# A float32r tile with two small start-up matmuls, and the SBUF scalar and semaphore given up to make room for it

A Trainium2 kernel in raw Bass, reviewed for correctness before it was run.

## The reference

~~~python
import jax, jax.numpy as jnp
from jax import lax
import numpy as np
import math
D_MODEL = 1024
BATCH = 1
SEQ = 1024
DEPTH = 2
N_HEADS = D_MODEL // 128
QK_NOPE_DIM = 64
QK_ROPE_DIM = 32
QK_HEAD_DIM = QK_NOPE_DIM + QK_ROPE_DIM
V_HEAD_DIM = 64
ATTN_WIDTH = N_HEADS * V_HEAD_DIM
Q_LORA_RANK = D_MODEL // 4
KV_LORA_RANK = D_MODEL // 4
ROPE_THETA = 10000.0
Q_BLOCK = 128
FOURIER_WIDTH = D_MODEL // 2
FOURIER_GROUP_DIM = 128
N_FOURIER_GROUPS = FOURIER_WIDTH // FOURIER_GROUP_DIM
N_BRANCHES = 2
NORM_EPS = 1e-6
IN_WIDTH = (Q_LORA_RANK + KV_LORA_RANK + QK_ROPE_DIM + ATTN_WIDTH
            + 2 * FOURIER_WIDTH + N_BRANCHES * D_MODEL)
def _rms_norm(x, g):
    xf = x.astype(jnp.float32)
    y = xf * lax.rsqrt(jnp.mean(xf * xf, axis=-1, keepdims=True) + NORM_EPS)
    return (y * g.astype(jnp.float32)).astype(x.dtype)
def _rope_tables(seq_len, dtype):
    half = QK_ROPE_DIM // 2
    inv_freq = ROPE_THETA ** (-jnp.arange(half, dtype=jnp.float32) / half)
    pos = jnp.arange(seq_len, dtype=jnp.float32)
    ang = pos[:, None] * inv_freq[None, :]
    return jnp.cos(ang).astype(dtype), jnp.sin(ang).astype(dtype)
def _apply_rope(x, cos, sin):
    half = QK_ROPE_DIM // 2
    x1, x2 = x[..., :half], x[..., half:]
    c, s = cos[:, None, :], sin[:, None, :]
    return jnp.concatenate([x1 * c - x2 * s, x2 * c + x1 * s], axis=-1)
def _split_in(p):
    sizes = [Q_LORA_RANK, KV_LORA_RANK, QK_ROPE_DIM, ATTN_WIDTH,
             FOURIER_WIDTH, FOURIER_WIDTH, D_MODEL]
    idx = []
    acc = 0
    for s in sizes:
        acc += s
        idx.append(acc)
    return jnp.split(p, idx, axis=-1)
def _bidirectional_attention(q, k, v):
    b, h, s, dk = q.shape
    nb = s // Q_BLOCK
    scale = QK_HEAD_DIM ** -0.5
    qb = q.reshape(b, h, nb, Q_BLOCK, dk).transpose(2, 0, 1, 3, 4)
    def one_block(q_blk):
        sc = jnp.einsum('bhqd,bhkd->bhqk', q_blk, k).astype(jnp.float32) * scale
        p = jax.nn.softmax(sc, axis=-1)
        return jnp.einsum('bhqk,bhkd->bhqd', p.astype(v.dtype), v)
    o = lax.map(one_block, qb)
    return o.transpose(1, 2, 0, 3, 4).reshape(b, h, s, V_HEAD_DIM)
def _mla_branch(c_q, c_kv, k_pe, q_latent_g, kv_latent_g, w_uq, w_ukv,
                q_head_g, k_head_g, cos, sin):
    b, s, _ = c_q.shape
    q = (_rms_norm(c_q, q_latent_g) @ w_uq).reshape(b, s, N_HEADS, QK_HEAD_DIM)
    kv = (_rms_norm(c_kv, kv_latent_g) @ w_ukv).reshape(b, s, N_HEADS, QK_NOPE_DIM + V_HEAD_DIM)
    k_nope, v = kv[..., :QK_NOPE_DIM], kv[..., QK_NOPE_DIM:]
    k_pe_h = jnp.broadcast_to(k_pe[:, :, None, :], (b, s, N_HEADS, QK_ROPE_DIM))
    k = jnp.concatenate([k_nope, k_pe_h], axis=-1)
    q = _rms_norm(q, q_head_g)
    k = _rms_norm(k, k_head_g)
    q = jnp.concatenate([q[..., :QK_NOPE_DIM], _apply_rope(q[..., QK_NOPE_DIM:], cos, sin)], axis=-1)
    k = jnp.concatenate([k[..., :QK_NOPE_DIM], _apply_rope(k[..., QK_NOPE_DIM:], cos, sin)], axis=-1)
    o = _bidirectional_attention(q.transpose(0, 2, 1, 3), k.transpose(0, 2, 1, 3),
                                 v.transpose(0, 2, 1, 3))
    return o.transpose(0, 2, 1, 3).reshape(b, s, ATTN_WIDTH)
def _fourier_branch(u):
    b, s, _ = u.shape
    ug = u.astype(jnp.float32).reshape(b, s, N_FOURIER_GROUPS, FOURIER_GROUP_DIM)
    f = jnp.real(jnp.fft.fft2(ug, axes=(1, 3), norm='ortho'))
    return f.reshape(b, s, FOURIER_WIDTH).astype(u.dtype)
def first_inputs(seed: int = 0) -> dict:
    key = jax.random.key(seed)
    ks = jax.random.split(key, 14)
    L, D = DEPTH, D_MODEL
    def nrm(k, shape, fan_in):
        return jax.random.normal(k, shape, jnp.float32) * fan_in ** -0.5
    def gain(k, shape):
        return 1.0 + 0.05 * jax.random.normal(k, shape, jnp.float32)
    return {
        "x": jax.random.normal(ks[0], (BATCH, SEQ, D), jnp.float32),
        "norm_g": gain(ks[1], (L, D)),
        "w_in": nrm(ks[2], (L, D, IN_WIDTH), D),
        "q_latent_g": gain(ks[3], (L, Q_LORA_RANK)),
        "kv_latent_g": gain(ks[4], (L, KV_LORA_RANK)),
        "w_uq": nrm(ks[5], (L, Q_LORA_RANK, N_HEADS * QK_HEAD_DIM), Q_LORA_RANK),
        "w_ukv": nrm(ks[6], (L, KV_LORA_RANK, N_HEADS * (QK_NOPE_DIM + V_HEAD_DIM)), KV_LORA_RANK),
        "q_head_g": gain(ks[7], (L, QK_HEAD_DIM)),
        "k_head_g": gain(ks[8], (L, QK_HEAD_DIM)),
        "w_attn_proj": nrm(ks[9], (L, ATTN_WIDTH, D), ATTN_WIDTH),
        "w_fourier_proj": nrm(ks[10], (L, FOURIER_WIDTH, D), FOURIER_WIDTH),
        "b_merge": 0.1 * jax.random.normal(ks[11], (L, N_BRANCHES, D), jnp.float32),
        "w_out": nrm(ks[12], (L, D, D), D) * (2 * DEPTH) ** -0.5,
    }
def first_block(x, norm_g, w_in, q_latent_g, kv_latent_g, w_uq, w_ukv, q_head_g,
              k_head_g, w_attn_proj, w_fourier_proj, b_merge, w_out):
    _, s, _ = x.shape
    cos, sin = _rope_tables(s, x.dtype)
    for l in range(DEPTH):
        h = _rms_norm(x, norm_g[l])
        p = h @ w_in[l]
        c_q, c_kv, k_pe, z_a, u_f, z_f, g_a, g_f = _split_in(p)
        o_a = _mla_branch(c_q, c_kv, k_pe, q_latent_g[l], kv_latent_g[l], w_uq[l], w_ukv[l],
                          q_head_g[l], k_head_g[l], cos, sin)
        y_a = (o_a * jax.nn.silu(z_a)) @ w_attn_proj[l]
        y_f = (_fourier_branch(u_f) * jax.nn.silu(z_f)) @ w_fourier_proj[l]
        m = (jax.nn.sigmoid(g_a + b_merge[l, 0]) * y_a
             + jax.nn.sigmoid(g_f + b_merge[l, 1]) * y_f)
        x = x + m @ w_out[l]
    return x
DEPTH_2 = 1
D_MIX = D_MODEL
ATT_HEADS = 8
ATT_HEAD_DIM = 64
ATT_WIDTH = ATT_HEADS * ATT_HEAD_DIM
KV_LATENT = 128
IDX_HEADS = 8
IDX_DIM = 32
TOPK_MAX = 256
SSM_WIDTH = D_MIX - ATT_WIDTH
GROUP_CH = 16
N_GROUPS = SSM_WIDTH // GROUP_CH
STATE = 64
DT_MIN = 0.001
DT_MAX = 0.1
LN_EPS = 1e-5
RMS_EPS = 1e-6
DEEPNORM_ALPHA = (2 * DEPTH_2) ** 0.25
DEEPNORM_BETA = (8 * DEPTH_2) ** -0.25
SPLITS = (ATT_WIDTH, KV_LATENT, IDX_HEADS * IDX_DIM, IDX_DIM, IDX_HEADS, ATT_WIDTH, SSM_WIDTH, SSM_WIDTH)
D_IN = sum(SPLITS)
def _split_points():
    pts, acc = [], 0
    for s in SPLITS[:-1]:
        acc += s
        pts.append(acc)
    return pts
def layer_norm(x, g, b):
    xf = x.astype(jnp.float32)
    mu = jnp.mean(xf, axis=-1, keepdims=True)
    var = jnp.mean(jnp.square(xf - mu), axis=-1, keepdims=True)
    y = (xf - mu) * lax.rsqrt(var + LN_EPS) * g.astype(jnp.float32) + b.astype(jnp.float32)
    return y.astype(x.dtype)
def rms_norm(x, g):
    xf = x.astype(jnp.float32)
    y = xf * lax.rsqrt(jnp.mean(jnp.square(xf), axis=-1, keepdims=True) + RMS_EPS)
    return y * g.astype(jnp.float32)
def dsa_attention(q, c_kv, q_idx, k_idx, w_idx, kv_g, w_uk, w_uv):
    bsz, seq, _ = q.shape
    n_sel = min(TOPK_MAX, seq // 4)
    n_blk = seq // Q_BLOCK
    c = rms_norm(c_kv, kv_g)
    qh = q.reshape(bsz, seq, ATT_HEADS, ATT_HEAD_DIM)
    q_lat = jnp.einsum('bshd,hcd->bshc', qh, w_uk).astype(jnp.float32) * (ATT_HEAD_DIM ** -0.5)
    qi = q_idx.reshape(bsz, seq, IDX_HEADS, IDX_DIM).astype(jnp.float32) * (IDX_DIM ** -0.5)
    ki = k_idx.astype(jnp.float32)
    wi = w_idx.astype(jnp.float32) * (IDX_HEADS ** -0.5)
    key_pos = jnp.arange(seq, dtype=jnp.int32)
    neg = jnp.finfo(jnp.float32).min
    def to_blocks(a):
        return jnp.moveaxis(a.reshape(bsz, n_blk, Q_BLOCK, *a.shape[2:]), 1, 0)
    def block(args):
        blk, ql_b, qi_b, wi_b = args
        q_pos = blk * Q_BLOCK + jnp.arange(Q_BLOCK, dtype=jnp.int32)
        causal = key_pos[None, :] <= q_pos[:, None]
        idx_logits = jnp.einsum('bthd,bsd->bths', qi_b, ki)
        index_score = jnp.einsum('bths,bth->bts', jax.nn.relu(idx_logits), wi_b)
        index_score = jnp.where(causal[None], index_score, neg)
        _, sel = lax.top_k(index_score, n_sel)
        valid = sel <= q_pos[None, :, None]
        c_sel = jax.vmap(lambda cb, ib: cb[ib])(c, sel)
        s = jnp.einsum('bthc,btkc->bthk', ql_b, c_sel)
        s = jnp.where(valid[:, :, None, :], s, neg)
        p = jax.nn.softmax(s, axis=-1)
        return jnp.einsum('bthk,btkc->bthc', p, c_sel)
    o_lat = lax.map(block, (jnp.arange(n_blk, dtype=jnp.int32), to_blocks(q_lat), to_blocks(qi), to_blocks(wi)))
    o_lat = jnp.moveaxis(o_lat, 0, 1).reshape(bsz, seq, ATT_HEADS, KV_LATENT)
    out = jnp.einsum('bshc,hcd->bshd', o_lat.astype(w_uv.dtype), w_uv)
    return out.reshape(bsz, seq, ATT_WIDTH).astype(q.dtype)
def _ssm_combine(e_i, e_j):
    a_i, b_i = e_i
    a_j, b_j = e_j
    return a_j * a_i, a_j * b_i + b_j
def s5_branch(u, log_dt, a_re, a_im, b_re, b_im, c_re, c_im, d_skip, w_glu, b_glu):
    bsz, seq, _ = u.shape
    f32 = jnp.float32
    u32 = u.astype(f32).reshape(bsz, seq, N_GROUPS, GROUP_CH)
    lam = lax.complex(a_re.astype(f32), a_im.astype(f32))
    dt = jnp.exp(log_dt.astype(f32))[:, None]
    a_bar = jnp.exp(lam * dt)
    b_bar = ((a_bar - 1.0) / lam)[..., None] * lax.complex(b_re.astype(f32), b_im.astype(f32))
    c_mat = lax.complex(c_re.astype(f32), c_im.astype(f32))
    bu = jnp.einsum('bsgc,gpc->bsgp', u32.astype(jnp.complex64), b_bar)
    a_seq = jnp.broadcast_to(a_bar[None, None], (1, seq, N_GROUPS, STATE))
    _, states = lax.associative_scan(_ssm_combine, (a_seq, bu), axis=1)
    y = jnp.einsum('bsgp,gcp->bsgc', states, c_mat).real + d_skip.astype(f32) * u32
    y = jax.nn.gelu(y.reshape(bsz, seq, SSM_WIDTH))
    h = jnp.einsum('bsc,ce->bse', y, w_glu.astype(f32)) + b_glu.astype(f32)
    val, gate = jnp.split(h, 2, axis=-1)
    return (val * jax.nn.sigmoid(gate)).astype(u.dtype)
def hybrid_layer(x, w_in, kv_g, w_uk, w_uv, log_dt, a_re, a_im, b_re, b_im, c_re, c_im, d_skip, w_glu, b_glu, w_out, ln_g, ln_b):
    proj = jnp.einsum('bsd,de->bse', x, w_in)
    q, c_kv, q_idx, k_idx, w_idx, gate_a, u, gate_s = jnp.split(proj, _split_points(), axis=-1)
    att = dsa_attention(q, c_kv, q_idx, k_idx, w_idx, kv_g, w_uk, w_uv)
    ssm = s5_branch(u, log_dt, a_re, a_im, b_re, b_im, c_re, c_im, d_skip, w_glu, b_glu)
    mixed = jnp.concatenate([att * jax.nn.silu(gate_a), ssm * jax.nn.silu(gate_s)], axis=-1)
    y = jnp.einsum('bse,ed->bsd', mixed, w_out)
    return layer_norm(DEEPNORM_ALPHA * x + y, ln_g, ln_b)
def second_inputs(seed: int = 0) -> dict:
    key = jax.random.key(seed)
    ks = jax.random.split(key, 19)
    f = jnp.float32
    L = DEPTH_2
    nrm = jax.random.normal
    x = nrm(ks[0], (BATCH, SEQ, D_MODEL), f)
    w_in = nrm(ks[1], (L, D_MODEL, D_IN), f) * (D_MODEL ** -0.5)
    kv_norm_g = 1.0 + 0.1 * nrm(ks[2], (L, KV_LATENT), f)
    w_uk = nrm(ks[3], (L, ATT_HEADS, KV_LATENT, ATT_HEAD_DIM), f) * (KV_LATENT ** -0.5)
    w_uv = nrm(ks[4], (L, ATT_HEADS, KV_LATENT, ATT_HEAD_DIM), f) * (KV_LATENT ** -0.5) * DEEPNORM_BETA
    log_dt = jax.random.uniform(ks[5], (L, N_GROUPS), f, minval=math.log(DT_MIN), maxval=math.log(DT_MAX))
    n = jnp.arange(STATE, dtype=f)
    a_re = -0.5 + 0.01 * nrm(ks[6], (L, N_GROUPS, STATE), f)
    a_im = jnp.pi * n + 0.01 * nrm(ks[7], (L, N_GROUPS, STATE), f)
    b_re = nrm(ks[8], (L, N_GROUPS, STATE, GROUP_CH), f) * ((2 * GROUP_CH) ** -0.5)
    b_im = nrm(ks[9], (L, N_GROUPS, STATE, GROUP_CH), f) * ((2 * GROUP_CH) ** -0.5)
    c_re = nrm(ks[10], (L, N_GROUPS, GROUP_CH, STATE), f) * ((2 * STATE) ** -0.5)
    c_im = nrm(ks[11], (L, N_GROUPS, GROUP_CH, STATE), f) * ((2 * STATE) ** -0.5)
    d_skip = nrm(ks[12], (L, N_GROUPS, GROUP_CH), f)
    w_glu = nrm(ks[13], (L, SSM_WIDTH, 2 * SSM_WIDTH), f) * (SSM_WIDTH ** -0.5)
    b_glu = 0.01 * nrm(ks[14], (L, 2 * SSM_WIDTH), f)
    w_out = nrm(ks[15], (L, D_MIX, D_MODEL), f) * (D_MIX ** -0.5) * DEEPNORM_BETA
    ln_g = 1.0 + 0.1 * nrm(ks[16], (L, D_MODEL), f)
    ln_b = 0.01 * nrm(ks[17], (L, D_MODEL), f)
    return {'x': x, 'w_in': w_in, 'kv_norm_g': kv_norm_g, 'w_uk': w_uk, 'w_uv': w_uv,
            'log_dt': log_dt, 'a_re': a_re, 'a_im': a_im, 'b_re': b_re, 'b_im': b_im,
            'c_re': c_re, 'c_im': c_im, 'd_skip': d_skip, 'w_glu': w_glu, 'b_glu': b_glu,
            'w_out': w_out, 'ln_g': ln_g, 'ln_b': ln_b}
def second_block(x, w_in, kv_norm_g, w_uk, w_uv, log_dt, a_re, a_im, b_re, b_im, c_re, c_im, d_skip, w_glu, b_glu, w_out, ln_g, ln_b):
    h = x
    for l in range(DEPTH_2):
        h = hybrid_layer(h, w_in[l], kv_norm_g[l], w_uk[l], w_uv[l], log_dt[l], a_re[l], a_im[l],
                         b_re[l], b_im[l], c_re[l], c_im[l], d_skip[l], w_glu[l], b_glu[l],
                         w_out[l], ln_g[l], ln_b[l])
    return h
def setup_inputs(seed=0):
    out = dict(first_inputs(seed))
    for name, value in second_inputs(seed + 1).items():
        if name != "x":
            out[name + "_2"] = value
    return out
def reference(
    x, norm_g, w_in, q_latent_g, kv_latent_g, w_uq, w_ukv, q_head_g, k_head_g, w_attn_proj,
    w_fourier_proj, b_merge, w_out, w_in_2, kv_norm_g_2, w_uk_2, w_uv_2, log_dt_2, a_re_2,
    a_im_2, b_re_2, b_im_2, c_re_2, c_im_2, d_skip_2, w_glu_2, b_glu_2, w_out_2, ln_g_2, ln_b_2,
):
    x = first_block(
        x, norm_g, w_in, q_latent_g, kv_latent_g, w_uq, w_ukv, q_head_g, k_head_g, w_attn_proj,
        w_fourier_proj, b_merge, w_out,
    )
    return second_block(
        x, w_in_2, kv_norm_g_2, w_uk_2, w_uv_2, log_dt_2, a_re_2, a_im_2, b_re_2, b_im_2,
        c_re_2, c_im_2, d_skip_2, w_glu_2, b_glu_2, w_out_2, ln_g_2, ln_b_2,
    )
_drawn_inputs = setup_inputs
def setup_inputs(seed=0):
    import zlib
    import numpy as np
    out = dict(_drawn_inputs(seed))
    spreads = {}
    factors = {'norm_g': 4.479,
     'q_latent_g': 8.0,
     'kv_latent_g': 8.0,
     'w_uq': 3.597,
     'w_ukv': 3.25,
     'q_head_g': 8.0,
     'k_head_g': 8.0,
     'w_attn_proj': 3.245,
     'b_merge': 8.0,
     'kv_norm_g_2': 8.0,
     'w_uk_2': 3.288,
     'w_uv_2': 2.678,
     'log_dt_2': 64.0,
     'a_re_2': 64.0,
     'a_im_2': 64.0,
     'b_re_2': 64.0,
     'b_im_2': 64.0,
     'c_re_2': 64.0,
     'c_im_2': 64.0,
     'b_glu_2': 64.0,
     'ln_b_2': 5.699}
    for name, (base, spread) in spreads.items():
        noise = np.random.default_rng([zlib.crc32(name.encode()), seed]).standard_normal(out[name].shape)
        drawn = base * np.exp(spread * noise) if base else spread * noise
        out[name] = __import__('jax').numpy.asarray(drawn.astype(out[name].dtype))
    for name, factor in factors.items():
        out[name] = (out[name] * factor).astype(out[name].dtype)
    return out
~~~

## The kernel before

This version passed the check below.

Parts that the change does not touch are left out, as marked.

~~~python
from contextlib import ExitStack
import numpy as np
import concourse.bass as bass
from concourse import mybir
ALU = mybir.AluOpType
ACT = mybir.ActivationFunctionType
AX = mybir.AxisListType
F32 = mybir.dt.float32
P = 128
S = 1024
D = 1024
NT = S // P
KD = D // P
L = 2
H = 8
QL = KVL = 256
NOPE, ROPE, VD = 64, 32, 64
QK = NOPE + ROPE
HR = ROPE // 2
AW = H * VD
FW = 512
FG = FW // P
HF = S // 2 + 1
EPS = 1e-6
C_PE, C_ZA, C_U, C_ZF = 512, 544, 1056, 1568
C_GA, C_GF = 2080, 3104
UNITS = H * NT
N_ROWS = KD + 4 + 2 * KD
ROUND = [1 + 2 * NT, 2 * NT, 8, NT, 4 * NT, NT + 1, 9, NT, 8, 8, 8 * KD, 2 * NT]
FIXED = [UNITS // 2, 0, UNITS // 2, 0, UNITS, UNITS, H, 4 * H]
BANK_USES = [sum((n + 7 - b) // 8 for n in ROUND) + FIXED[b] for b in range(8)]
CHUNKS = [(3, "c"), (1, "u"), (2, "up"), (1, "dft"), (1, "za"), (1, "zf")]
CHUNKS += [(4, f"gate{m}") for m in range(KD)] + [(1, "out0"), (1, "out1")]
W_SLOTS = 2
C_COLS = QL + KVL + ROPE
W_DMAS = [sum(n for n, _ in CHUNKS[s::W_SLOTS]) for s in range(W_SLOTS)]
W_TAKES = [sum(n > 0 for n, _ in CHUNKS[s::W_SLOTS]) for s in range(W_SLOTS)]
KVC = 128
IH, ID = 8, 32
TOPK = 256
CH, NG, NST = 16, 32, 64
SW = CH * NG
CL = 8
NC = S // CL
NPAIR = NG // 2
HP = NPAIR // 4
ALPHA = 2 ** 0.25
LN_EPS = 1e-5
MASKED = -3.0e38
TAKEN = -3.4e38
C2_C, C2_GA, C2_U, C2_GS = 512, 936, 1448, 1960
NIDX = C2_GA - C2_C
# ... lines 53 to 77 left out
        self.layer, self.per, self.start = layer, per, self.n
    def leave(self, layers):
        assert self.n - self.start == self.per, (self.n - self.start, self.per)
        self.layer, self.n = None, self.start + layers * self.per
    def done(self, ins):
        ins.then_inc(self.sem, 1)
        self.n += 1
    def wait(self):
        self.eng.wait_ge(self.sem, self.n if self.layer is None else self.layer * self.per + self.n)
    def link(self, ins):
        self.done(ins)
        self.wait()
def build(nc, a, out, dbg=None):
    with ExitStack() as ctx:
        def sb(name, shape, dt=F32):
            return ctx.enter_context(nc.sbuf_tensor(name, shape, dt))
        def sem(name):
            return ctx.enter_context(nc.semaphore(name))
        PS = ctx.enter_context(nc.psum_tensor("PS", [P, 8, 512], F32))
        hT = sb("hT", [P, KD, S])
        R0 = sb("R0", [P, 8, 1024])
        R1 = sb("R1", [P, 8, 1024])
        R2a = sb("R2a", [P, 4, 1024])
        R2b = sb("R2b", [P, 4, 1024])
        R3a = sb("R3a", [P, 4, 1024])
        R3b = sb("R3b", [P, 4, 1024])
        W = sb("W", [P, W_SLOTS, KD * C_COLS])
        ident = sb("ident", [P, P])
        dft_d = sb("dft_d", [P, 2 * P])
        u_mid = sb("u_mid", [P, FG, P])
        cosT = sb("cosT", [P, NT, HR])
        sinT = sb("sinT", [P, NT, HR])
        eps = sb("eps", [P, 1])
        rows = sb("rows", [P, P])
        pT = sb("pT", [P, N_ROWS])
        gq = sb("gq", [P, QK])
        gk = sb("gk", [P, QK])
        ssx = sb("ssx", [P, NT])
        rsx = sb("rsx", [P, NT])
        ssc = sb("ssc", [P, 2 * NT])
        ssh = sb("ssh", [P, 2, NT, H])
        rsh = sb("rsh", [P, 2, NT, H])
        kpe = sb("kpe", [P, NT, ROPE])
        kro = sb("kro", [P, NT, ROPE])
        rt = sb("rt", [P, 4, NT, HR])
        rtp = sb("rtp", [P, 4, NT, HR])
        negm = sb("negm", [P, UNITS])
        rsum = sb("rsum", [P, UNITS])
        rinv = sb("rinv", [P, UNITS])
        mark = sb("mark", [P, 1])
        epsl = sb("epsl", [P, 1])
        x1 = R1
        xn = [R2a[:, t, :] if t < 4 else R2b[:, t - 4, :] for t in range(NT)]
        c_tok = R2a[:, :, :].rearrange("p a b -> p (a b)").rearrange("p (t c) -> p t c", t=NT)
        cT = R2b
        uT = R3a
        fold = R3b[:, :, :].rearrange("p a b -> p (a b)").rearrange("p (g e s) -> p g e s", g=FG, e=2)
        V = R3a[:, :, :].rearrange("p a b -> p (a b)").rearrange("p (j c) -> p j c", j=NT)
        fT = R3b
        odd = R2a[:, 0:2, :].rearrange("p a b -> p (a b)").rearrange("p (g s) -> p g s", g=FG)
        v_mid = R2a[0:1, 2, 0:512]
        r0 = R0[:, :, :].rearrange("p a b -> p (a b)")
        r1 = R1[:, :, :].rearrange("p a b -> p (a b)")
        q_tok = r0[:, 0:NT * H * QK].rearrange("p (t c) -> p t c", t=NT)
        stage = r0[:, NT * H * QK:NT * H * QK + 2 * NT * QK].rearrange("p (s t c) -> p s t c", s=2, t=NT)
        tmp = r0[:, NT * H * QK:NT * H * QK + 1024].rearrange("p (i c) -> p i c", i=2)
        k_tok = r1[:, 0:4096].rearrange("p (t h c) -> p t h c", t=NT, h=H)
        v_tok = r1[:, 4096:8192].rearrange("p (t h c) -> p t h c", t=NT, h=H)
        r2a = R2a[:, :, :].rearrange("p a b -> p (a b)")
        o_tok = r2a.rearrange("p (t c) -> p t c", t=NT)
        Pb = [R2b[:, 0, :], R2b[:, 1, :]]
        PT = [R2b[:, 2, :], R2b[:, 3, :]]
        qT = [R3a[:, 0, :], R3a[:, 1, :]]
        kT = [R3a[:, 2, :], R3a[:, 3, :]]
        oT = R2b
        mT = R0
        sg = R3a[:, :, :].rearrange("p a b -> p (a b)").rearrange("p (i c) -> p i c", c=512)
        def flat(t):
            return t[:, :, :].rearrange("p a b -> p (a b)")
        r3a, r3b, r2b, hTf = flat(R3a), flat(R3b), flat(R2b), flat(hT)
        xT = hT
        sel, at = [], 0
        for t in range(NT):
            w = (t + 1) * P
            half, lo = (r2a, at) if t < 7 else (r2b, 0)
            sel.append(half[:, lo:lo + w])
            at += w
        c2 = r2b[:, 1024:2048].rearrange("p (t c) -> p t c", t=NT)
        c2T = r2b[:, 2048:3072]
        kiz = r0[:, 0:4096].rearrange("p (i s) -> p i s", i=4)
        qiT = r3a[:, 0:2048].rearrange("p (m s) -> p m s", m=2)
        rl = [r3a[:, 2048:3072], r3a[:, 3072:4096]]
        wtok = ssh[:, 0, :, :]
        m8 = ssc[:, 0:8]
        U = r0[:, 0:4096].rearrange("p (j c) -> p j c", j=CL)
        U4 = r0[:, 0:4096].rearrange("p (g j c) -> p g j c", g=NG, j=CL)
        Y = U
        UT = r0[:, 4096:8192].rearrange("p (g c) -> p g c", g=NG)
        yT = r0[:, 4096:8192].rearrange("p (k s) -> p k s", k=4)
        prow = r3b[:, 3328:3712].rearrange("p (i c) -> p i c", i=3)
# ... lines 178 to 182 left out
        CT = flat(u_mid).rearrange("p (i q c) -> p i q c", i=2, q=NPAIR)
        Bb = rt[:, :, :, :].rearrange("p a b c -> p (a b c)").rearrange("p (i q c) -> p i q c", i=2, q=NPAIR)
        Braw = r3b[:, 1728:2240].rearrange("p (i q c) -> p i q c", i=2, q=NPAIR)
        s5c = gk[:, 0:3 * NPAIR].rearrange("p (i q) -> p i q", i=3)
        apow = kpe[:, :, :].rearrange("p a b -> p (a b)").rearrange("p (i q j) -> p i q j", i=2, q=NPAIR)
        def part(t, lo, f, n=1024):
            return t[:, lo + n * (f % 2):lo + n * (f % 2) + n]
        G = [part(r3b, 0, f).rearrange("p (i q j c) -> p i q j c", i=2, q=HP, j=CL) for f in range(2)]
        st_ = [part(r3b, 0, f).rearrange("p (i q c) -> p i q c", i=2, q=HP) for f in range(2)]
        M1 = [part(r3b, 2048, f).rearrange("p (i q c) -> p i q c", i=2, q=HP) for f in range(2)]
        X = M1
        K16 = [part(r3a, 0, f)[0:CH].rearrange("p (g c) -> p g c", g=2 * HP) for f in range(2)]
        rot = [part(r3a, 0, f).rearrange("p (i q c) -> p i q c", i=2, q=HP) for f in range(2)]
        TT = [part(r3a, 2048, f).rearrange("p (g c) -> p g c", g=2 * HP) for f in range(2)]
        ca_re = [part(r2b, 3072, f, 512).rearrange("p (q i c) -> p q i c", q=HP, i=CL) for f in range(2)]
        ca_ni = [x.rearrange("p (q i c) -> p q i c", q=HP, i=CL) for x in
                 (r2a[:, 3584:4096], rtp[:, :, :, :].rearrange("p a b c -> p (a b c)"))]
        mix = R1
        DT = rinv[0:CH, 0:NG]
        dtmp = kro[0:CH, 0:2 * HP, 0:CH]
        vb = [r3b[:, 0:512], r3b[:, 512:1024]]
        gb = [r3b[:, 1024:1536], r3b[:, 1536:2048]]
        kvg = sinT[:, :, :].rearrange("p a b -> p (a b)")
        qT2 = R3a
        wuk = r3b[:, 2048:2560]
        wukT = CT.rearrange("p i q c -> p (i q c)").rearrange("p (m c) -> p m c", m=4)
        wuv = Bb.rearrange("p i q c -> p (i q c)").rearrange("p (h d) -> p h d", h=H)
        qlT = R0
        Pb2 = [r3b[:, 0:1024], r3b[:, 1024:2048]]
        xt = [r3b[:, 2048:3072], r3b[:, 3072:4096]]
        lng, lnb = r3a[:, 0:1024], r3a[:, 1024:2048]
        att = [r3a[:, 2048:2560], r3a[:, 2560:3072]]
        olT = [r3a[:, 3072:3584], r3a[:, 3584:4096]]
        PT2 = [hTf[:, i * 4096:(i + 1) * 4096].rearrange("p (k c) -> p k c", k=NT) for i in range(2)]
        tri = dft_d[:, 0:P]
        ki4 = r3b[:, 2304:2304 + KD * 4 * ID].rearrange("p (k c) -> p k c", k=KD)
        xres = nc.dram_tensor("xres", (S, D), F32, kind="Internal").ap()
        full = [sem(f"bank_full{b}") for b in range(8)]
        free = [sem(f"bank_free{b}") for b in range(8)]
        w_in_slot = [sem(f"w_loaded{s}") for s in range(W_SLOTS)]
        w_used = [sem(f"w_used{s}") for s in range(W_SLOTS)]
        s_const = sem("constants_loaded")
        s_xin = sem("x_loaded")
        s_par = sem("parameters_loaded")
        s_xsave = sem("x_saved")
        s_xback = sem("x_reloaded")
        s_init = sem("memsets_done")
        s_std = sem("x_std_ready")
        s_xn = sem("x_normed")
        s_hT = sem("hT_ready")
        s_pT = sem("parameters_turned")
        s_c = sem("c_evacuated")
        s_cstd = sem("c_std_ready")
        s_cn = sem("c_normed")
        s_cT = sem("cT_ready")
        s_kpe = sem("kpe_evacuated")
        s_uT = sem("uT_ready")
        s_fold = sem("folded")
        s_V = sem("spectrum_ready")
        s_fT = sem("fT_ready")
        s_sq = sem("head_squares_ready")
        s_ss = sem("head_sums_ready")
        s_q = sem("q_evacuated")
        s_ssall = sem("all_head_sums_ready")
        s_hstd = sem("head_std_ready")
        s_hrs = sem("head_rstd_ready")
        s_stage = sem("qk_staged")
        s_qkT = sem("qkT_ready")
        s_nm = sem("neg_max_ready")
        s_o = sem("head_output_ready")
        s_oT = sem("oT_ready")
        s_silu = sem("silu_ready")
        s_sm = sem("silu_multiplied")
        s_sig = sem("sigmoid_ready")
        s_sigused = sem("sigmoid_used")
        s_mT = sem("mT_ready")
        s_xnew = sem("x_new_ready")
        s2_par = sem("second_parameters_loaded")
        s2_rows = sem("second_rows_loaded")
        s2_ld = sem("log_dt_spread")
        s2_ki = sem("indexer_key_weights_repeated")
        s2_kz = sem("indexer_key_zeros_ready")
        s2_c = sem("second_latent_normed")
        s2_relu = sem("index_relu_ready")
        s2_acc = sem("index_relu_added")
        s2_sel = sem("selection_ready")
        s2_prep = sem("s5_parameters_ready")
        s2_G = sem("s5_input_powers_ready")
        s2_CA = sem("s5_output_powers_ready")
        s2_K = sem("s5_kernel_ready")
        s2_TT = [sem(f"s5_toeplitz_loaded{i}") for i in range(2)]
        s2_TT0 = sem("s5_toeplitz_zeroed")
        s2_R = sem("s5_rotations_ready")
        s2_w = sem("s5_states_turned_back")
        s2_z = sem("s5_scanned")
        s2_X = sem("s5_states_ready")
        s2_glu = sem("glu_ready")
        s2_wk = sem("wuk_loaded")
        s2_wv = sem("wuv_loaded")
        s2_ln = sem("ln_parameters_loaded")
        s2_nm = sem("masked_scores_ready")
        s2_xt = [sem(f"x_tile_loaded{i}") for i in range(2)]
        s2_r = sem("centred_ready")
        s2_sq = sem("ln_std_ready")
        s2_o = sem("out_tile_ready")
        s2_od = [sem(f"out_tile_written{i}") for i in range(2)]
        s_dve = sem("dve_steps")
        s_act = sem("act_steps")
        s_pool = sem("pool_steps")
        s_out = sem("output_written")
        marks = {}
        block = ctx.enter_context(nc.Block())
        @block.tensor
        def _(pe):
            bk = Banks(full, free)
            pe.wait_ge(s_const, 64)
            pe.wait_ge(s_init, 3)
            def begin(b):
                pe.wait_ge(free[b], bk.take(b))
                return PS[:, b, :]
            def weights(l, i):
                s = i % W_SLOTS
                pe.wait_ge(w_in_slot[s], 16 * (l * W_DMAS[s] + sum(n for n, _ in CHUNKS[s:i + 1:W_SLOTS])))
                return W[:, s, :]
            def k_of(slot):
                return slot[:, 0:4096].rearrange("p (k c) -> p k c", k=8)
            with pe.Fori(0, L) as l:
                bk.enter(l)
                pe.wait_ge(s_par, 96 * l + 96)
                b0 = begin(0)
                pe.transpose(b0[:, 0:P], rows[:, :], ident[:, :]).then_inc(full[0], 1)
                hT_free = []
                for t in range(NT):
                    pe.wait_ge(s_xn, l * NT + t + 1)
                    for j in range(2):
                        b = (1 + 2 * t + j) % 8
                        o = begin(b)
                        for k in range(4):
                            f = 4 * j + k
                            mm = pe.transpose(o[:, k * P:(k + 1) * P], xn[t][:, f * P:(f + 1) * P], ident[:, :])
                        mm.then_inc(full[b], 1)
                    hT_free.append((b, bk.count(b)))
                wc = weights(l, 0).rearrange("p (k c) -> p k c", k=8)
                for t in range(NT):
                    pe.wait_ge(free[hT_free[t][0]], hT_free[t][1])
                    b = (2 * t) % 8
                    for lo, hi, o in ((0, QL + ROPE, begin(b)), (QL + ROPE, C_COLS, begin(b + 1))):
                        for k in range(KD):
                            mm = pe.matmul(o[:, 0:hi - lo], hT[:, k, t * P:(t + 1) * P], wc[:, k, lo:hi],
                                           start=(k == 0), stop=(k == 7))
                        mm.then_inc(full[b + (lo > 0)], 1)
                wu = k_of(weights(l, 1))
                for m in range(4):
                    for n in range(2):
                        b = 2 * m + n
                        o = begin(b)
                        for k in range(KD):
                            mm = pe.matmul(o, wu[:, k, m * P:(m + 1) * P], hT[:, k, n * 512:(n + 1) * 512],
                                           start=(k == 0), stop=(k == 7))
                            if m == n == k == 0:
                                mm.then_inc(w_used[0], 1)
                        mm.then_inc(full[b], 1)
                for t in range(NT):
                    pe.wait_ge(s_cn, l * NT + t + 1)
                    o = begin(t % 8)
                    for k in range(4):
                        mm = pe.transpose(o[:, k * P:(k + 1) * P], c_tok[:, t, k * P:(k + 1) * P], ident[:, :])
# ... lines 350 to 370 left out
                for j in range(NT):
                    o = begin(j % 8)
                    e, s0 = j // 4, (j % 4) * P
                    for g in range(FG):
                        og = o[:, g * P:(g + 1) * P]
                        mm = pe.matmul(og, fold[:, g, e, s0:s0 + P], dft_d[:, e * P:(e + 1) * P],
                                       start=True, stop=True)
                        if j == g == 0:
                            mm.then_inc(w_used[0], 1)
                    mm.then_inc(full[j % 8], 1)
                o = begin(0)
                for g in range(FG):
                    mm = pe.matmul(o[0:1, g * P:(g + 1) * P], u_mid[:, g, 0:1], dft_d[:, 0:P], start=True, stop=True)
                mm.then_inc(full[0], 1)
                pe.wait_ge(free[7], bk.count(7))
                pe.wait_ge(free[0], bk.count(0))
                wd = weights(l, 3)[:, 0:KD * HF].rearrange("p (k c) -> p k c", k=8)
                for g in range(FG):
                    gs = slice(g * P, (g + 1) * P)
                    o = begin(g)
                    for j in range(4):
                        pe.matmul(o, V[:, j, gs], wd[:, j, 0:512], start=(j == 0), stop=False)
                    pe.matmul(o, v_mid[:, gs], wd[0:1, 4, 0:512], start=False, stop=True).then_inc(full[g], 1)
                    o = begin(4 + g)
                    for j in range(4, 8):
# ... lines 396 to 398 left out
                for g in range(FG):
                    gs = slice(g * P, (g + 1) * P)
                    for j in range(4):
                        pe.matmul(o[:, g:g + 1], V[:, j, gs], wd[:, j, 512:HF], start=(j == 0), stop=False)
                    mm = pe.matmul(o[:, g:g + 1], v_mid[:, gs], wd[0:1, 4, 512:HF], start=False, stop=True)
                mm.then_inc(full[0], 1)
                def qk_turn(h, i):
# ... lines 406 to 413 left out
                def scores(u):
# ... lines 415 to 421 left out
                    for n in range(2):
                        mm = pe.matmul(PS[:, b + n, :], qT[h % 2][0:QK, t * P:(t + 1) * P],
                                       kT[h % 2][0:QK, n * 512:(n + 1) * 512], start=True, stop=True)
                    mm.then_inc(full[b], 1)
                def p_turn(u):
# ... lines 427 to 434 left out
                def pv(u):
# ... lines 436 to 440 left out
                    for k in range(NT):
                        mm = pe.matmul(PS[:, 6, t * VD:(t + 1) * VD], PT[u % 2][:, k * P:(k + 1) * P],
                                       v_tok[:, k, h, :], start=(k == 0), stop=(k == 7))
                    if t == NT - 1:
# ... lines 445 to 477 left out
                for m in range(KD):
                    g = weights(l, 6 + m)[:, 0:24 * P].rearrange("p (k c) -> p k c", c=P)
                    first = True
                    for n in range(2):
                        for br in range(4):
# ... lines 483 to 512 left out
            for t in range(NT):
                for j in range(2):
                    b = (2 * t + j) % 8
                    o = begin(b)
                    for k in range(4):
                        f = 4 * j + k
                        mm = pe.transpose(o[:, k * P:(k + 1) * P], x1[:, t, f * P:(f + 1) * P], ident[:, :])
                    mm.then_inc(full[b], 1)
            x_done = [bk.count(b) for b in range(8)]
# ... lines 522 to 571 left out
            def s5_kernel(f):
# ... lines 573 to 581 left out
                for i in range(2):
                    o = begin(2 + i)
                    for k in range(HP):
                        q, r_ = k, slice(NST * i, NST * i + NST)
                        qq = f * HP + q
                        for (lo, hi, cr, ci) in ((0, CH, CT[r_, 0, qq, :], CT[r_, 1, qq, :]),
                                                 (CH, P, ca_re[p][r_, q, 0:CL - 1, :], ca_ni[p][r_, q, 0:CL - 1, :])):
                            oo = o[0:CH, k * P + lo:k * P + hi]
                            pe.matmul(oo, Bb[r_, 0, qq, :], cr, start=True, stop=False)
                            mm = pe.matmul(oo, Bb[r_, 1, qq, :], ci, start=False, stop=True)
                    mm.then_inc(full[2 + i], 1)
                marks["kernel", f] = bk.count(3)
            def s5_states(f):
                p = f % 2
                pe.wait_ge(free[1], m1_free[f])
                for i in range(2):
                    o = begin(4 + i)
                    for q in range(HP):
                        for hh in range(2):
                            mm = pe.matmul(o[hh * NST:(hh + 1) * NST, q * NC:(q + 1) * NC],
                                           M1[p][:, i, q, hh * NST:(hh + 1) * NST], UT[:, 2 * (f * HP + q) + hh, :],
                                           start=True, stop=True)
                    mm.then_inc(full[4 + i], 1)
                marks["states", f] = bk.count(5)
            def s5_outputs(f):
# ... lines 607 to 609 left out
                for i in range(2):
                    o = begin(6 + i)
                    for k in range(HP):
                        g = 2 * k + i
                        q, r_ = k, slice(NST * i, NST * i + NST)
                        og = o[:, k * P:(k + 1) * P]
                        pe.matmul(og, UT[:, 2 * HP * f + g, :], TT[p][:, g, :], start=True, stop=False)
                        pe.matmul(og, X[p][r_, 0, q, :], ca_re[p][r_, q, :, :], start=False, stop=False)
                        mm = pe.matmul(og, X[p][r_, 1, q, :], ca_ni[p][r_, q, :, :], start=False, stop=True)
                    mm.then_inc(full[6 + i], 1)
                marks["y", f] = bk.count(7)
            for b in range(8):
                pe.wait_ge(free[b], bk.count(b))
            for v in range((NT - 2) * IH):
# ... lines 624 to 627 left out
                for n in range((w + 511) // 512):
                    mm = pe.matmul(PS[:, b + n, 0:min(512, w - 512 * n)],
                                   qiT[:, h // 4, t * P:(t + 1) * P],
                                   kiz[:, h % 4, n * 512:min(w, n * 512 + 512)], start=True, stop=True)
                    if n == 0 and w > 512 and v == 2 * IH:
                        mm.then_inc(w_used[0], 1)
# ... lines 634 to 706 left out
            for h in range(H):
                for n in range(2):
# ... lines 709 to 711 left out
                    pe.matmul(o, wukT[r_, h // 2, :], qT2[r_, h // 2, n * 512:(n + 1) * 512],
                              start=True, stop=True).then_inc(full[b], 1)
            marks["qlat"] = bk.count(0)
            marks["attention"] = list(bk.n)
# ... lines 716 to 718 left out
            def scores2(u):
# ... lines 720 to 723 left out
                for n in range((w + 511) // 512):
                    mm = pe.matmul(PS[:, b + n, 0:min(512, w - 512 * n)], qlT[:, h, t * P:(t + 1) * P],
                                   c2T[:, n * 512:min(w, n * 512 + 512)], start=True, stop=True)
                mm.then_inc(full[b], 1)
            def p_turn2(u):
# ... lines 729 to 747 left out
            def att_out(t):
                o = begin(7)
                pe.wait_ge(free[6], ol_free[1])
                for h in range(H):
                    mm = pe.matmul(o[:, h * VD:(h + 1) * VD], olT[h // 4][:, (h % 4) * P:(h % 4 + 1) * P], wuv[:, h, :],
                                   start=True, stop=True)
                mm.then_inc(full[7], 1)
            def att_turn(t):
# ... lines 756 to 761 left out
            def out_half(t, n, half):
# ... lines 763 to 766 left out
                wo = k_of(weights2(6 + n)) if t == half == 0 else k_of(W[:, n, :])
                o = begin(6 + n) if half == 0 else PS[:, 6 + n, :]
                for k in range(4 * half, 4 * half + 4):
                    mm = pe.matmul(o, mix[:, k, t * P:(t + 1) * P], wo[:, k, :], start=(k == 0), stop=(k == 7))
# ... lines 771 to 796 left out
        def _(sp):
            sp.dma_start(x1[:, :, :], a["x"][0].rearrange("(t p) d -> p t d", p=P)).then_inc(s_xin, 16)
            sp.dma_start(ident[:, :], a["c_ident"]).then_inc(s_const, 16)
            sp.dma_start(dft_d[:, :], a["c_dft_d"]).then_inc(s_const, 16)
# ... lines 801 to 846 left out
            with sp.Fori(0, L) as l:
# ... lines 848 to 855 left out
                chunk(l, 1)
                sp.dma_start(xres.rearrange("(t p) d -> p t d", p=P), x1[:, :, :]).then_inc(s_xsave, 16)
                for i in range(2, 6):
                    chunk(l, i)
                sp.wait_ge(s_o, l + 1)
                sp.wait_ge(s_xsave, l * 16 + 16)
                sp.dma_start(x1[:, :, :], xres.rearrange("(t p) d -> p t d", p=P)).then_inc(s_xback, 16)
                for i in range(6, len(CHUNKS)):
                    chunk(l, i)
# ... lines 865 to 891 left out
            for i, n in enumerate(["c_re_2", "c_im_2"]):
                for hh in range(2):
                    small(craw[:, 4 * i:4 * i + 4, hh * NST:(hh + 1) * NST],
                          a[n][0].rearrange("g c p -> (g c) p").rearrange("(k r) p -> r k p", r=P), s2_par)
            for i, n in enumerate(["b_re_2", "b_im_2"]):
                small(Braw[:, i], a[n][0].rearrange("(q h) p c -> (h p) q c", h=2), s2_par)
            load2(1, cols(C2_U, SW))
            small(xres.rearrange("(t p) d -> p t d", p=P), x1[:, :, :], s_xsave)
            load2(2, cols(C2_GA, AW))
            for f in range(4):
                if f == 2:
                    load2(3, cols(C2_GS, SW))
                if f >= 2:
                    sp.wait_ge(full[7], marks["y", f - 2])
                sp.wait_ge(s2_K, f + 1)
                for j in range(CL):
                    sp.dma_start(TT[f % 2][j * CH:(j + 1) * CH, :, j * CH:P], K16[f % 2][:, :, 0:(CL - j) * CH]
                                 ).then_inc(s2_TT[f % 2], 16)
            load2(4, lambda slot: [(slot.rearrange("p (k c) -> p k c", k=4),
                                    a["w_glu_2"][0].rearrange("(k p) c -> p k c", p=P))])
            load2(5, cols(0, AW))
            sp.wait_ge(full[7], marks["y", 3])
            small(wuk.rearrange("p (h d) -> p h d", h=H), a["w_uk_2"][0].rearrange("h c d -> c h d"), s2_wk)
            small(wuv, a["w_uv_2"][0].rearrange("h c d -> c h d"), s2_wv)
            for n in range(2):
                load2(6 + n, lambda slot, n=n: [(slot.rearrange("p (k c) -> p k c", k=KD),
                      a["w_out_2"][0, :, n * 512:(n + 1) * 512].rearrange("(k p) c -> p k c", p=P))])
            sp.wait_ge(full[0], marks["qlat"])
            small(lng, a["ln_g_2"][0].partition_broadcast(P), s2_ln)
            small(lnb, a["ln_b_2"][0].partition_broadcast(P), s2_ln)
            sp.wait_ge(s_xsave, 16 * (L + 1))
            for t in range(NT):
                if t >= 2:
                    sp.wait_ge(s2_od[t % 2], 16 * (t // 2))
                small(xt[t % 2], xres[t * P:(t + 1) * P, :], s2_xt[t % 2])
                if t >= 1:
                    sp.wait_ge(s2_o, t)
                    small(out[0, (t - 1) * P:t * P, :], xt[(t - 1) % 2], s2_od[(t - 1) % 2])
            sp.wait_ge(s2_o, NT)
            small(out[0, (NT - 1) * P:, :], xt[(NT - 1) % 2], s2_od[(NT - 1) % 2])
            for i in range(2):
                sp.wait_ge(s2_od[i], 16 * (NT // 2))
        @block.scalar
        def _(act):
            bk = Banks(full, free)
            st = Steps(act, s_act)
            PER = NT + 2 * NT
            act.wait_ge(s_init, 3)
            act.wait_ge(s_xin, 16)
            def arrive(b):
                act.wait_ge(full[b], bk.take(b) + 1)
                return PS[:, b, :]
            with act.Fori(0, L) as l:
                bk.enter(l)
                st.enter(l, PER)
                act.wait_ge(s_xnew, l + 1)
                for t in range(NT):
                    st.link(act.activation(xn[t], x1[:, t, :], ACT.Square, accum_out=ssx[:, t:t + 1]))
                    act.activation(ssx[:, t:t + 1], ssx[:, t:t + 1], ACT.Sqrt, bias=eps[:, :], scale=1.0 / D
                                   ).then_inc(s_std, 1)
                bk.skip(ROUND[0])
                for t in range(NT):
                    b = (2 * t) % 8
                    for j in range(2):
                        o = arrive(b + j)
                        st.done(act.activation(cT[:, j, 0:256], o[:, 0:256], ACT.Square,
                                               accum_out=ssc[:, 2 * t + j:2 * t + j + 1]))
                        act.activation(c_tok[:, t, j * 256:(j + 1) * 256], o[:, 0:256], ACT.Copy)
                        if j == 0:
                            act.activation(kpe[:, t, :], o[:, QL:QL + ROPE], ACT.Copy).then_inc(free[b], 1)
                    st.wait()
                    act.activation(ssc[:, 2 * t:2 * t + 2], ssc[:, 2 * t:2 * t + 2], ACT.Sqrt, bias=eps[:, :],
                                   scale=1.0 / QL).then_inc(free[b + 1], 1)
                for b in range(8):
                    o = arrive(b)
                    act.activation(uT[:, b // 2, (b % 2) * 512:(b % 2 + 1) * 512], o, ACT.Copy).then_inc(free[b], 1)
                bk.skip(ROUND[3])
                for t in range(NT):
                    for j in range(4):
                        i = 4 * t + j
                        b = i % 8
                        o = arrive(b)
                        n_before = l * 4 * NT + i - 1
                        if i >= 2:
                            act.wait_ge(s_ss, n_before)
                        if j < 2:
                            act.activation(q_tok[:, t, j * 4 * QK:(j + 1) * 4 * QK], o[:, 0:4 * QK], ACT.Copy)
                            act.activation(tmp[:, i % 2, 0:4 * QK], o[:, 0:4 * QK], ACT.Square).then_inc(free[b], 1)
                        else:
                            act.activation(tmp[:, i % 2, 0:4 * NOPE].rearrange("p (h c) -> p h c", h=4),
                                           o.rearrange("p (h c) -> p h c", h=4)[:, :, 0:NOPE], ACT.Square
                                           ).then_inc(s_sq, 1)
                for j in range(NT):
                    o = arrive(j)
                    act.activation(V[:, j, :], o, ACT.Copy).then_inc(free[j], 1)
                act.wait_ge(s_ssall, l + 1)
                act.activation(rsh[:, :, :, :], ssh[:, :, :, :], ACT.Sqrt, bias=eps[:, :], scale=1.0 / QK
                               ).then_inc(s_hstd, 1)
                o = arrive(0)
# ... lines 991 to 1004 left out
                for u in range(UNITS + 1):
# ... lines 1006 to 1009 left out
                    if u < UNITS:
                        b = 2 * (u % 2)
                        bk.take(b)
                        act.wait_ge(s_nm, l * UNITS + u + 1)
                        act.activation(Pb[u % 2], PS[:, b:b + 2, :].rearrange("p a c -> p (a c)"), ACT.Exp,
                                       bias=negm[:, u:u + 1], accum_out=rsum[:, u:u + 1]).then_inc(free[b], 1)
                    if 1 <= u % NT <= 4 and u // NT + 1 < H:
# ... lines 1017 to 1044 left out
            def flat_bank(b, lo, hi):
                return PS[:, b:b + 2, :].rearrange("p a c -> p (a c)")[:, lo:hi]
            for t in range(NT):
                b = (2 * t) % 8
# ... lines 1049 to 1164 left out
            def ln_std(t):
                act.wait_ge(s2_r, t + 1)
                st.link(act.activation(r2b[:, 3072:4096], xt[t % 2], ACT.Square, accum_out=rsx[:, t:t + 1]))
                act.activation(rsx[:, t:t + 1], rsx[:, t:t + 1], ACT.Sqrt, bias=epsl[:, :], scale=1.0 / D
                               ).then_inc(s2_sq, 1)
            for u in range(H * NT):
# ... lines 1171 to 1208 left out
        def _(dve):
            bk = Banks(full, free)
            st = Steps(dve, s_dve)
            PER = 1 + NT + NT + 4 + 2 * NT + 9 + H
# ... lines 1213 to 1220 left out
            def arrive(b):
                dve.wait_ge(full[b], bk.take(b) + 1)
                return PS[:, b, :]
            with dve.Fori(0, L) as l:
                bk.enter(l)
# ... lines 1226 to 1231 left out
                def norm(t):
                    dve.wait_ge(s_std, l * NT + t + 1)
                    st.link(dve.reciprocal(rsx[:, t:t + 1], ssx[:, t:t + 1]))
                    dve.tensor_scalar(xn[t], x1[:, t, :], rsx[:, t:t + 1], None, ALU.mult).then_inc(s_xn, 1)
                norm(0)
                for t in range(NT):
# ... lines 1238 to 1325 left out
                for u in range(UNITS + 1):
                    if u < UNITS:
                        b = 2 * (u % 2)
                        arrive(b)
                        if u % NT == NT - 1:
                            sums_ready.append(bk.count(b))
                        dve.tensor_reduce(negm[:, u:u + 1], PS[:, b:b + 2, :].rearrange("p a c -> p (a c)"), AX.X,
                                          ALU.max, negate=True).then_inc(s_nm, 1)
                    if u >= 1:
                        o = arrive(4)
# ... lines 1336 to 1340 left out
                dve.wait_ge(free[6], bk.count(6))
                dve.memset(mark[:, :], 0.0).then_inc(s_o, 1)
                bk.skip(ROUND[7])
                for b in range(8):
# ... lines 1345 to 1365 left out
                for n in range(2):
                    for t in range(NT):
                        o = arrive(t)
                        xx = x1[:, t, n * 512:(n + 1) * 512]
                        dve.tensor_tensor(xx, xx, o, ALU.add).then_inc(free[t], 1)
                for b in range(8):
                    dve.wait_ge(free[b], bk.count(b))
                dve.memset(mark[:, :], 0.0).then_inc(s_xnew, 1)
            bk.leave(L)
            st.leave(L)
            dve.memset(epsl[:, :], LN_EPS).then_inc(s_init, 1)
            dve.wait_ge(s2_rows, 16 * 7)
            dve.tensor_copy(prow[0:NPAIR, 0, :].rearrange("q (h p) -> q h p", h=2),
# ... lines 1379 to 1408 left out
            ROUNDER = 1.5 * 2.0 ** 23
            def exp(dst, src):
# ... lines 1411 to 1421 left out
                ts(p, p, 1.0, None, ALU.add)
                ki = v("eki").bitcast(mybir.dt.int32)
                ts(ki, k, 127.0, 8388608.0, ALU.add, ALU.mult)
                tt(dst, p, v("eki"), ALU.mult)
            def sincos(sn, cs, z):
# ... lines 1427 to 1467 left out
                tt(cs, x2, m, ALU.mult)
            dt_, zr, zi = v("dt"), v("zr"), v("zi")
            exp(dt_, lam[:, 0, :])
            tt(zr, lam[:, 1, :], dt_, ALU.mult)
# ... lines 1472 to 1628 left out
            for u in range(H * NT):
# ... lines 1630 to 1635 left out
                if u >= 2:
                    bp = 2 * (u % 2)
                    dve.wait_ge(full[4 + (((u - 2) // H) >= 4)], bk.count(4 + (((u - 2) // H) >= 4)))
                dve.tensor_tensor_reduce(Pb2[u % 2][:, 0:w], PS[:, b:b + 2, :].rearrange("p a c -> p (a c)")[:, 0:w],
                                         sel[t], -1.0, 3.4e38, ALU.add, ALU.min, negm[:, u:u + 1]).then_inc(s2_nm, 1)
                if u >= 1:
# ... lines 1642 to 1668 left out
        def _(pool):
# ... lines 1670 to 1765 left out
            def rotations(f):
                p = f % 2
                pool.wait_ge(s2_TT[f % 2], 16 * CL * (f // 2 + 1))
                R = rot[p]
# ... lines 1770 to 1803 left out
            def rotate(f):
                p = f % 2
                R = rot[p]
# ... lines 1807 to 1875 left out
def kernel(**inputs):
# ... lines 1877 to 1880 left out
    for name, v in {**inputs, **tables()}.items():
        v = np.ascontiguousarray(v)
        arrays[f"in_{name}"] = v
        a[name] = nc.dram_tensor(f"in_{name}", v.shape, mybir.dt.from_np(v.dtype), kind="ExternalInput").ap()
    out = nc.dram_tensor("out_0", (1, S, D), F32, kind="ExternalOutput").ap()
# ... lines 1886 to 1889 left out
~~~

## The change

The change adds a small float32r tile to the otherwise fp32 kernel. ScalarE fills it by a rounding copy from the first eight columns of x, and TensorE multiplies it by itself twice into a corner of PSUM bank 0 before the layer loop starts. The products are discarded, so the main computation keeps its results. SBUF room comes from letting the layer-norm epsilon share the one-column `mark` tile, and the new semaphore takes the place of `s_c`.

~~~diff
--- before.py
+++ after.py
@@ -123,10 +123,12 @@
         rtp = sb("rtp", [P, 4, NT, HR])
         negm = sb("negm", [P, UNITS])
         rsum = sb("rsum", [P, UNITS])
         rinv = sb("rinv", [P, UNITS])
+        frt = sb("frt", [P, 8], mybir.dt.float32r)
         mark = sb("mark", [P, 1])
-        epsl = sb("epsl", [P, 1])
+        epsl = mark
+        epsl = mark
         x1 = R1
         xn = [R2a[:, t, :] if t < 4 else R2b[:, t - 4, :] for t in range(NT)]
         c_tok = R2a[:, :, :].rearrange("p a b -> p (a b)").rearrange("p (t c) -> p t c", t=NT)
         cT = R2b
@@ -230,9 +232,9 @@
         s_std = sem("x_std_ready")
         s_xn = sem("x_normed")
         s_hT = sem("hT_ready")
         s_pT = sem("parameters_turned")
-        s_c = sem("c_evacuated")
+        s_frt = sem("frt")
         s_cstd = sem("c_std_ready")
         s_cn = sem("c_normed")
         s_cT = sem("cT_ready")
         s_kpe = sem("kpe_evacuated")
@@ -296,8 +298,12 @@
         def _(pe):
             bk = Banks(full, free)
             pe.wait_ge(s_const, 64)
             pe.wait_ge(s_init, 3)
+            pe.wait_ge(s_frt, 1)
+            pe.matmul(PS[0:8, 0, 0:8], frt[:, :], frt[:, :], start=True, stop=True)
+            pe.matmul(PS[0:8, 0, 0:8], frt[:, :], frt[:, :], start=True, stop=True).then_inc(s_frt, 1)
+            pe.wait_ge(s_frt, 2)
             def begin(b):
                 pe.wait_ge(free[b], bk.take(b))
                 return PS[:, b, :]
             def weights(l, i):
@@ -937,8 +943,9 @@
             st = Steps(act, s_act)
             PER = NT + 2 * NT
             act.wait_ge(s_init, 3)
             act.wait_ge(s_xin, 16)
+            act.activation(frt[:, :], x1[:, 0, 0:8], ACT.Copy).then_inc(s_frt, 1)
             def arrive(b):
                 act.wait_ge(full[b], bk.take(b) + 1)
                 return PS[:, b, :]
             with act.Fori(0, L) as l:
~~~

## The check

The check is the build for the chip, then a run in the instruction-level simulator with its race detector on. The run must end, and the outputs must be finite and agree with the reference within bounds. The ways it can end:

A. it passes
B. a data race: two accesses to the same memory (SBUF, PSUM or DRAM) that nothing orders, a PSUM bank conflict among them
C. a semaphore race: a wait that different increments can meet, or an increment or clear that is not ordered with a wait and can change what the wait sees
D. deadlock or hang: instructions wait on each other for ever, whether the build finds the cycle, the simulator stops, or the run times out
E. NaN or inf turns up in an output or on the way
F. wrong values: finite, but they differ from the reference by more than the check allows
G. a read of memory that was never written or still holds another tile's data, or an access out of bounds
H. the build refuses the kernel: no space, an operand or instruction that the hardware rules do not allow, or a check of the builder such as low-precision accumulation
I. the chip stops the program with an error

## The review, before the run

**New tile `frt`.** The only writer is `act.activation(frt[:, :], x1[:, 0, 0:8], ACT.Copy).then_inc(s_frt, 1)`. It comes after `act.wait_ge(s_xin, 16)`, and one DMA supplies those 16, so x1 has landed. All 128 partitions and 8 columns are written. TensorE reads the tile after `pe.wait_ge(s_frt, 1)`. There is no uninitialised read.

**Semaphore `s_frt`.** ScalarE adds 1 and TensorE's second matmul adds 1. TensorE's increment follows its own wait for 1, so only ScalarE can meet the first wait. The wait for 2 needs both increments. All of this lies outside the `Fori` loops, so nothing is counted per trip. ScalarE waits only on `s_init` and `s_xin` beforehand, and neither needs TensorE, so there is no cycle.

**PSUM bank 0.** The matmuls write `PS[0:8, 0, 0:8]`. Every other engine first touches a bank after an increment of `full[b]` that TensorE has not made yet, so no collision is possible. `pe.wait_ge(s_frt, 2)` precedes the first `begin(0)`, and the `full`/`free` counts are untouched. The second matmul overwrites the first on one in-order engine, both with `start=True, stop=True`. The next transpose into the bank overwrites the corner, and nothing reads the products.

**WAR on x1.** ScalarE's read of x1 completes before `s_frt` reaches 1. TensorE work, and hence every later overwrite of R1, stands behind that.

**SBUF space.** The listed tensors before the change add up to 212,732 bytes per partition, and about 212,800 are usable. The new tile needs 32 bytes and `epsl` gives back 4. Unpadded, 212,760 fits. If slots are rounded to 32 or 64 bytes, the exchange is neutral.

**`s_c`.** No shown line waits on or increments it. The latent norm uses `free[b + 1]` and `s_cn`. A hidden use would be a NameError at build.

**`epsl = mark`.** The repeated line is harmless. In the loop, `mark` is only a target for `dve.memset(mark[:, :], 0.0)`, which carries `s_o` and `s_xnew`. No shown line reads it there. After `leave`, `dve.memset(epsl[:, :], LN_EPS)` writes 1e-5, and ScalarE reads it in `ln_std` much later, behind `s2_r`. No shown second-block line clears `mark` again. Even a stray clear would change only the epsilon added to the variance, with a negligible effect on values, although it might be a race.

**Least trusted place.** In the last trip, `dve.memset(mark[:, :], 0.0).then_inc(s_xnew, 1)` is followed directly by the memset of the same bytes through `epsl`. No VectorE wait stands between them. Previously these were two tensors. The earlier `s_o` and `s_xnew` memsets are separated by chains through SP, ScalarE and TensorE, so this back-to-back write pair is new.

VectorE is strict FIFO and both instructions are identical memsets, so 1e-5 lands last. The Trainium skill's "VectorE: DVE Perf Modes" measures same-engine read-after-write as unsafe, which explains `Steps.link`. It reports no such failure for write-after-write. A detector that demands a semaphore for every same-engine overlap would still report it. The per-`j` scratch `cT[:, j, 0:256]` hints that the author may have been avoiding exactly that.

**float32r legality.** Both operands are float32r, and the producer writes that dtype, so rounding is explicit. The output is fp32 at partition 0, with N = 8 and M = 8. The "PSUM" page of the Trainium skill mentions float32r matmuls running with a forced column group, so the form exists. An unseen minimum or shape rule is the remaining build risk.

**Numerics.** No value in the output path depends on `frt`. The remaining arithmetic is unchanged.

Chances: A 54%, B 27%, C 2%, D 2%, E 1%, F 2%, G 1%, H 10%, I 1%.

Forecast: A

## The result

The version failed with a data race.

~~~text
RaceCondition: Single-core race (core 0)
WRITE(mark) without proper synchronization with prior op WRITE(mark) which is DVE instruction #747, but this WRITE is only synchronized with DVE instructions through #746.
Prior Instruction I-10110 : DVE Memset wait:S[bank_free7]>=R[DVE_tmp_10084] out=[dt.float32@mark_set:[[1, 128], [1, 1]]] mode=Const constant=0  update:S[x_new_ready]++1
Current Instruction I-10113 : DVE Memset out=[dt.float32@mark_set:[[1, 128], [1, 1]]] mode=Const constant=925353388  update:S[memsets_done]++1
~~~

## The repair

A later version passed the same check. Against the failing version:

~~~diff
--- before.py
+++ after.py
@@ -118,22 +118,21 @@
         ssh = sb("ssh", [P, 2, NT, H])
         rsh = sb("rsh", [P, 2, NT, H])
         kpe = sb("kpe", [P, NT, ROPE])
         kro = sb("kro", [P, NT, ROPE])
         rt = sb("rt", [P, 4, NT, HR])
         rtp = sb("rtp", [P, 4, NT, HR])
         negm = sb("negm", [P, UNITS])
         rsum = sb("rsum", [P, UNITS])
         rinv = sb("rinv", [P, UNITS])
-        frt = sb("frt", [P, 8], mybir.dt.float32r)
-        mark = sb("mark", [P, 1])
-        epsl = mark
-        epsl = mark
+        frt = sb("frt", [P, 4], mybir.dt.float32r)
+        me = sb("me", [P, 2])
+        mark, epsl = me[:, 0:1], me[:, 1:2]
         x1 = R1
         xn = [R2a[:, t, :] if t < 4 else R2b[:, t - 4, :] for t in range(NT)]
         c_tok = R2a[:, :, :].rearrange("p a b -> p (a b)").rearrange("p (t c) -> p t c", t=NT)
         cT = R2b
         uT = R3a
         fold = R3b[:, :, :].rearrange("p a b -> p (a b)").rearrange("p (g e s) -> p g e s", g=FG, e=2)
         V = R3a[:, :, :].rearrange("p a b -> p (a b)").rearrange("p (j c) -> p j c", j=NT)
         fT = R3b
         odd = R2a[:, 0:2, :].rearrange("p a b -> p (a b)").rearrange("p (g s) -> p g s", g=FG)
@@ -294,20 +293,20 @@
         s_out = sem("output_written")
         marks = {}
         block = ctx.enter_context(nc.Block())
         @block.tensor
         def _(pe):
             bk = Banks(full, free)
             pe.wait_ge(s_const, 64)
             pe.wait_ge(s_init, 3)
             pe.wait_ge(s_frt, 1)
-            pe.matmul(PS[0:8, 0, 0:8], frt[:, :], frt[:, :], start=True, stop=True)
-            pe.matmul(PS[0:8, 0, 0:8], frt[:, :], frt[:, :], start=True, stop=True).then_inc(s_frt, 1)
+            pe.matmul(PS[0:4, 0, 0:4], frt[:, :], frt[:, :], start=True, stop=True)
+            pe.matmul(PS[0:4, 0, 0:4], frt[:, :], frt[:, :], start=True, stop=True).then_inc(s_frt, 1)
             pe.wait_ge(s_frt, 2)
             def begin(b):
                 pe.wait_ge(free[b], bk.take(b))
                 return PS[:, b, :]
             def weights(l, i):
                 s = i % W_SLOTS
                 pe.wait_ge(w_in_slot[s], 16 * (l * W_DMAS[s] + sum(n for n, _ in CHUNKS[s:i + 1:W_SLOTS])))
                 return W[:, s, :]
             def k_of(slot):
@@ -938,19 +937,19 @@
             for i in range(2):
                 sp.wait_ge(s2_od[i], 16 * (NT // 2))
         @block.scalar
         def _(act):
             bk = Banks(full, free)
             st = Steps(act, s_act)
             PER = NT + 2 * NT
             act.wait_ge(s_init, 3)
             act.wait_ge(s_xin, 16)
-            act.activation(frt[:, :], x1[:, 0, 0:8], ACT.Copy).then_inc(s_frt, 1)
+            act.activation(frt[:, :], x1[:, 0, 0:4], ACT.Copy).then_inc(s_frt, 1)
             def arrive(b):
                 act.wait_ge(full[b], bk.take(b) + 1)
                 return PS[:, b, :]
             with act.Fori(0, L) as l:
                 bk.enter(l)
                 st.enter(l, PER)
                 act.wait_ge(s_xnew, l + 1)
                 for t in range(NT):
                     st.link(act.activation(xn[t], x1[:, t, :], ACT.Square, accum_out=ssx[:, t:t + 1]))
~~~

## Which parts matter

Each of these was run through the same check:

- only the part of the repair at lines 127 to 130 (from `frt = sb("frt", [P, 8], mybir.dt.float32r)`) of the failing version: was refused by the build ("AssertionError: matmul output partition dimension mismatch: expected 4 (lhsT free dimension), but got 8 /   line 1892, in kernel: build(nc, a, out) /   line 296, in build: @block.tensor")
- only the part of the repair at lines 303 to 304 (from `pe.matmul(PS[0:8, 0, 0:8], frt[:, :], frt[:, :], start=True, stop=True`) of the failing version: was refused by the build ("AssertionError: matmul output partition dimension mismatch: expected 8 (lhsT free dimension), but got 4 /   line 1893, in kernel: build(nc, a, out) /   line 297, in build: @block.tensor")
- only the part of the repair at lines 947 to 947 (from `act.activation(frt[:, :], x1[:, 0, 0:8], ACT.Copy).then_inc(s_frt, 1)`) of the failing version: was refused by the build ("AssertionError: activation free size mismatch: AP[0] has 8 elements per partition, AP[1] has 4 elements per partition /   line 1893, in kernel: build(nc, a, out) /   line 940, in build: @block.scalar")
- the repair without its part at lines 127 to 130 (from `frt = sb("frt", [P, 8], mybir.dt.float32r)`) of the failing version: was refused by the build ("AssertionError: matmul output partition dimension mismatch: expected 8 (lhsT free dimension), but got 4 /   line 1893, in kernel: build(nc, a, out) /   line 297, in build: @block.tensor")
- the repair without its part at lines 303 to 304 (from `pe.matmul(PS[0:8, 0, 0:8], frt[:, :], frt[:, :], start=True, stop=True`) of the failing version: was refused by the build ("AssertionError: matmul output partition dimension mismatch: expected 4 (lhsT free dimension), but got 8 /   line 1892, in kernel: build(nc, a, out) /   line 296, in build: @block.tensor")
- the repair without its part at lines 947 to 947 (from `act.activation(frt[:, :], x1[:, 0, 0:8], ACT.Copy).then_inc(s_frt, 1)`) of the failing version: was refused by the build ("AssertionError: activation free size mismatch: AP[0] has 4 elements per partition, AP[1] has 8 elements per partition /   line 1892, in kernel: build(nc, a, out) /   line 939, in build: @block.scalar")

## Why

The change drops the separate `epsl` tensor and writes `epsl = mark`, so two names now mean the same 4 bytes on every partition.

At the foot of the VectorE loop body stands `dve.memset(mark[:, :], 0.0).then_inc(s_xnew, 1)`. After the loop come `bk.leave(L)`, `st.leave(L)` and then `dve.memset(epsl[:, :], LN_EPS).then_inc(s_init, 1)`. No wait is written between the two memsets.

The message names exactly this pair. The prior instruction has constant 0, updates `x_new_ready` and writes `mark_set`; that is the memset in the loop body. The current instruction updates `memsets_done`, the name of `s_init`. Its constant 925353388 is 0x3727C5AC, the fp32 bit pattern of 1e-5, which is `LN_EPS`. It also writes `mark_set`, and its line lists no wait.

The earlier memset is VectorE instruction #747, and the later one is known to be synchronised only through #746. So the last wait that VectorE made covers everything up to #746 and stops one short of the write it overlaps. The checker does not take VectorE's program order as an order between these two overlapping writes. That does not carry over to every engine: the repaired version passed with two TensorE matmuls into `PS[0:4, 0, 0:4]` and no wait between them. Before the change the two memsets wrote different tensors and needed no order.

The other printed memset of `mark`, the one carrying `s_o`, is not in the message. Waits on the `free` semaphores stand between it and the `s_xnew` memset of the same trip.

In the repair, `me = sb("me", [P, 2])` with `mark, epsl = me[:, 0:1], me[:, 1:2]` removes the fault. The two names become two columns of one tensor, on different bytes. This cures the race and does not merely quiet the check: with no shared byte, no order is needed. It also means that no `mark` memset can overwrite the epsilon.

The rest of the repair narrows `frt` from 8 columns to 4, with the matmul outputs and the ScalarE copy narrowed to match. Nothing in the message mentions `frt`, `PS` or `s_frt`, and no line there orders the two memsets.

The runs of parts do not separate the two. The part at lines 127 to 130 holds both the `me` lines and the new width of `frt`. Every partial version left the widths disagreeing and was refused by the build on a shape mismatch, before any race could be checked. That coupling says nothing about the race.

The smallest repair that the evidence supports is the `me` pair alone, with `frt` left at `[P, 8]` (not run). By the listed sizes the total would be 212,764 bytes per partition against about 212,800, if slots are not padded. Whether allocation rounding made the narrower `frt` necessary is not settled. Keeping the alias and making VectorE wait for the earlier memset's completion before the second would also order the pair (not run).

The check stopped at its first report. The failing run therefore does not show whether the aliased tile would have raised a further one, for instance against ScalarE's `bias=epsl[:, :]` read in `ln_std`.

## On a chip

Nothing shown says that it would do harm. The Trainium skill page "VectorE: DVE Perf Modes" measures stale data for a same-engine read that follows a write with no semaphore, but reports no case of two writes. The "PSUM" page gives the VectorE queue as strict FIFO, so 1e-5 would be expected to land last, though neither page measures that. By the printed code, if the zero did land last, the layer norm would only lose a 1e-5 term added to the variance.

## The review in hindsight

The review named the very pair that failed and put 27% on B, but forecast A. It wrote that the `s_xnew` memset "is followed directly by the memset of the same bytes through `epsl`" and that "No VectorE wait stands between them."

The step that went wrong is letting "VectorE is strict FIFO and both instructions are identical memsets, so 1e-5 lands last." decide the forecast. That sentence argues about the value which finally stays in memory. The check asks whether something orders the two accesses, and the forecast leaned on queue order although the review itself said that a detector could still report the pair. The memsets are not identical in what they write, either: one writes 0 and the other 1e-5.

The code held evidence against that assumption. `Steps.link` increments a semaphore and then waits for it on the same engine, so this kernel does not rely on queue order there. The ScalarE loop gives its back-to-back `Square` writes separate scratch, `cT[:, j, 0:256]`, and calls `st.wait()` before the next `t` writes there again. The review noticed both and gave them too little weight.

Its findings on `frt`, bank 0, `s_frt` and `s_c` agree with what is shown: the failing version built, and the only report was about `mark`.

## What to carry to other kernels

When a change merges two tensors to save space, list every write and read of both names in the order each engine issues them, and look, between each overlapping pair, for a wait that covers the completion of the earlier access, two writes on one engine included. Two adjacent VectorE instructions that wrote the same bytes with no wait between them were a race to this checker, even though both are memsets and the last value is plain. Here the pair stood where a loop's last instruction meets the first one after the loop. Two columns of one small tensor passed this check where one shared column did not.
